# A change to a kernel

A Trainium2 kernel in Tile for eight cores. Each change is traced through the code before it is run; then its result is given, and at the end why.

## The inputs

From the reference program:

~~~python
D_MODEL = 2048
BATCH = 1
SEQ = 512
DEPTH = 1
ATT_HEADS = 8
ATT_HEAD_DIM = 128
ATT_WIDTH = ATT_HEADS * ATT_HEAD_DIM
DILATION_PATTERNS = ((128, 1), (512, 4), (2048, 16))
BLOCK = 128
MLSTM_HEADS = 4
MLSTM_HEAD_DIM = 256
MLSTM_WIDTH = MLSTM_HEADS * MLSTM_HEAD_DIM
MLSTM_CHUNK = 64
CONV_WIDTH = 4
NORM_EPS = 1e-6
IN_SPLITS = (ATT_WIDTH,) * 4 + (MLSTM_WIDTH,) * 5 + (2 * MLSTM_HEADS, D_MODEL, D_MODEL)
IN_COLS = sum(IN_SPLITS)
kernel_name = 'hybrid_dilated_attn_mlstm_block'
_drawn_inputs = setup_float32
def setup_float32(seed: int = 0) -> dict:
    key = jax.random.key(0)
    ks = jax.random.split(key, 16)
    nrm = jax.random.normal
    f32 = jnp.float32
    x = nrm(ks[0], (BATCH, SEQ, D_MODEL), f32)
    c = nrm(ks[1], (BATCH, D_MODEL), f32)
    norm_gain = 1.0 + 0.02 * nrm(ks[2], (DEPTH, D_MODEL), f32)
    w_ada = nrm(ks[3], (DEPTH, D_MODEL, 3 * D_MODEL), f32) * (0.5 * D_MODEL ** -0.5)
    b_ada = 0.02 * nrm(ks[4], (DEPTH, 3 * D_MODEL), f32)
    w_in = nrm(ks[5], (DEPTH, D_MODEL, IN_COLS), f32) * (D_MODEL ** -0.5)
    b_i = 0.1 * nrm(ks[6], (DEPTH, MLSTM_HEADS), f32)
    b_f = jnp.linspace(3.0, 6.0, MLSTM_HEADS, dtype=f32)[None] + 0.1 * nrm(ks[7], (DEPTH, MLSTM_HEADS), f32)
    b_gate_if = jnp.concatenate([b_i, b_f], axis=-1)
    conv_w = nrm(ks[8], (DEPTH, CONV_WIDTH, 2 * MLSTM_WIDTH), f32) * (CONV_WIDTH ** -0.5)
    conv_b = 0.02 * nrm(ks[9], (DEPTH, 2 * MLSTM_WIDTH), f32)
    mlstm_norm_gain = 1.0 + 0.02 * nrm(ks[10], (DEPTH, MLSTM_WIDTH), f32)
    w_proj_attn = nrm(ks[11], (DEPTH, ATT_WIDTH, D_MODEL), f32) * (ATT_WIDTH ** -0.5)
    w_proj_mlstm = nrm(ks[12], (DEPTH, MLSTM_WIDTH, D_MODEL), f32) * (MLSTM_WIDTH ** -0.5)
    w_out = nrm(ks[13], (DEPTH, D_MODEL, D_MODEL), f32) * (D_MODEL ** -0.5)
    final_gain = 1.0 + 0.02 * nrm(ks[14], (D_MODEL,), f32)
    return {'x': x, 'c': c, 'norm_gain': norm_gain, 'w_ada': w_ada, 'b_ada': b_ada, 'w_in': w_in,
            'b_gate_if': b_gate_if, 'conv_w': conv_w, 'conv_b': conv_b,
            'mlstm_norm_gain': mlstm_norm_gain, 'w_proj_attn': w_proj_attn,
            'w_proj_mlstm': w_proj_mlstm, 'w_out': w_out, 'final_gain': final_gain}
def setup_float32(seed=0):
    import zlib
    import numpy as np
    out = dict(_drawn_inputs(seed))
    spreads = {}
    factors = {'norm_gain': 8.0,
     'b_ada': 3.777,
     'conv_b': 200.0,
     'mlstm_norm_gain': 105.792,
     'final_gain': 19.955}
    for name, (base, spread) in spreads.items():
        noise = np.random.default_rng([zlib.crc32(name.encode()), seed]).standard_normal(out[name].shape)
        drawn = base * np.exp(spread * noise) if base else spread * noise
        out[name] = __import__('jax').numpy.asarray(drawn.astype(out[name].dtype))
    for name, factor in factors.items():
        out[name] = (out[name] * factor).astype(out[name].dtype)
    return out
def setup_inputs():
    return {k: jnp.asarray(v).astype(jnp.bfloat16) for k, v in setup_float32(0).items()}
~~~

## The kernel

This version passes the check below.

~~~python
import numpy as np
import concourse.bass as bass
from concourse import mybir
BF = mybir.dt.bfloat16
F32 = mybir.dt.float32
ACT = mybir.ActivationFunctionType
ALU = mybir.AluOpType
AX = mybir.AxisListType
GROUPS = [list(range(8))]
EPS = 1e-6
def input_shard_spec():
    return {}
def kernel(tc, ins, outs):
    nc = tc.nc
    import ml_dtypes
    ident_np = np.eye(128, dtype=np.float32)
    c_i = np.arange(512)[None, :]
    p_i = np.arange(128)[:, None]
    delta = 384 + p_i - c_i
    cnt = ((delta >= 0) & (delta <= 128)).astype(np.float32)
    cnt += ((delta >= 0) & (delta % 4 == 0)).astype(np.float32)
    cnt += ((delta >= 0) & (delta % 16 == 0)).astype(np.float32)
    lcnt = np.where(cnt > 0, np.log(np.maximum(cnt, 1.0)), -1e30).astype(np.float32)
    slopes = 2.0 ** (-np.arange(1, 9, dtype=np.float32))
    slopes_np = -np.broadcast_to(slopes.reshape(4, 1, 2), (4, 128, 2)).astype(np.float32)
    tri_np = (p_i <= np.arange(128)[None, :]).astype(ml_dtypes.bfloat16)
    c_identb = nc.inline_tensor(ident_np.astype(ml_dtypes.bfloat16), name="c_identb")
    c_identf = nc.inline_tensor(ident_np, name="c_identf")
    c_delta = nc.inline_tensor(delta.astype(np.float32), name="c_delta")
    c_lcnt = nc.inline_tensor(lcnt, name="c_lcnt")
    c_slope = nc.inline_tensor(np.ascontiguousarray(slopes_np), name="c_slope")
    c_tri = nc.inline_tensor(tri_np, name="c_tri")
    x, cvec, w_ada, w_in = ins["x"], ins["c"], ins["w_ada"], ins["w_in"]
    import contextlib
    st = contextlib.ExitStack()
    with st:
        cp = st.enter_context(tc.sbuf_pool(name="const", bufs=1))
        wp = st.enter_context(tc.sbuf_pool(name="wring", bufs=14))
        RS = [128, 16, 264]
        wk = st.enter_context(tc.sbuf_pool(name="work", bufs=2))
        ps = st.enter_context(tc.psum_pool(name="ps", bufs=5))
        pa = st.enter_context(tc.psum_pool(name="pa", bufs=3))
        big = []
        def load(out, in_, depth=3):
            d = nc.sync.dma_start(out=out, in_=in_)
            if len(big) >= depth:
                tc.add_manual_dep(
                    d.ins, big[-depth].ins.name,
                    mybir.DependencyInfo(mybir.DependencyClass.Sync, mybir.DependencyReason.DATA),
                    reason="queue depth")
            big.append(d)
            return d
        def small(out, in_):
            return nc.scalar.dma_start(out=out, in_=in_)
        ct = cp.tile([128, 16], BF, name="ct")
        identb = cp.tile([128, 128], BF, name="identb")
        prow = cp.tile([80, 128], BF, name="prow")
        wa_view = w_ada[0].rearrange("(p k) c -> p k c", p=128)
        xt, wa = [], []
        ET = mybir.EngineType
        def load_x(i):
            if i % 2 == 0:
                xh = wp.tile(RS, BF, name=f"xh{i}", tag="w")
                load_x.cur = xh[:].rearrange("p a b -> p (a b)")[:, 0:4096].rearrange("p (a b) -> p a b", a=2)
            load(load_x.cur[:, i % 2, :], x[0][i * 128:(i + 1) * 128, :], depth=3)
            xt.append(load_x.cur[:, i % 2, :])
        with tc.manual_schedule(engines={ET.SP, ET.Activation}):
            for i in range(3):
                load_x(i)
            small(identb[:], c_identb[:, :])
            small(ct[:], cvec[0].rearrange("(p k) -> p k", p=128))
            small(prow[0:16, :], ins["norm_gain"][0].rearrange("(a b) -> a b", b=128))
            small(prow[16:64, :], ins["b_ada"][0].rearrange("(a b) -> a b", b=128))
            small(prow[64:80, :], ins["final_gain"].rearrange("(a b) -> a b", b=128))
            pid = nc.partition_id()
            pair = nc.s_assert_within(pid >> 1, 0, 3)
            role = nc.s_assert_within(pid & 1, 0, 1)
            for i in range(2):
                t = wp.tile(RS, BF, name=f"wa{i}", tag="w")
                for hh in range(2):
                    load(t[:, hh * 8:(hh + 1) * 8, 0:256],
                         wa_view[:, hh * 8:(hh + 1) * 8, bass.ds(pid * 256 + i * 2048, 256)])
                wa.append(t)
            load_x(3)
        crow = cp.tile([6, 512], BF, name="crow")
        nc.gpsimd.memset(crow[:], 0.0)
        bif = cp.tile([128, 8], BF, name="bif")
        identf = cp.tile([128, 128], F32, name="identf")
        slope = cp.tile([128, 2], F32, name="slope")
        tri = cp.tile([128, 128], BF, name="tri")
        def mids():
            nc.sync.dma_start(out=slope[:], in_=c_slope[bass.ds(pair, 1), :, :].rearrange("a p c -> (a p) c"))
            for qk in range(2):
                nc.sync.dma_start(out=crow[0:4, qk * 256:(qk + 1) * 256],
                                  in_=ins["conv_w"][0][:, bass.ds(pair * 256 + qk * 1024, 256)])
                nc.sync.dma_start(out=crow[4:5, qk * 256:(qk + 1) * 256],
                                  in_=ins["conv_b"][:, bass.ds(pair * 256 + qk * 1024, 256)])
            nc.sync.dma_start(out=crow[5:6, 0:256], in_=ins["mlstm_norm_gain"][:, bass.ds(pair * 256, 256)])
            nc.sync.dma_start(out=bif[:], in_=ins["b_gate_if"][0:1, :].partition_broadcast(128))
            nc.sync.dma_start(out=tri[:], in_=c_tri[:, :])
            nc.sync.dma_start(out=identf[:], in_=c_identf[:, :])
        wv = w_in[0].rearrange("(kt p) c -> p kt c", p=128)
        offs = [pair * 256 + role * 4096,
                pair * 256 + 1024 + role * 4096,
                pair * 256 + 2048 + role * 4096,
                pair * 256 + 3072 + role * 4096,
                (pair * 512 + 9224) * (1 - role) + (pair * 256 + 8192) * role,
                (pair * 512 + 9480) * (1 - role) + (pair * 512 + 11528) * role,
                pair * 512 + 11272]
        offs[4] = pair * 512 + 9224 - role * (pair * 256 + 1032)
        offs[5] = pair * 512 + 9480 + role * 2048
        offs = [nc.s_assert_within(o, 0, 13320 - 256) for o in offs]
        pieces = []
        for j in range(7):
            t = wp.tile(RS, BF, name=f"win{j}", tag="w")
            if j == 1:
                mids()
            if j == 2:
                nc.sync.dma_start(out=t[:, :, 256:264], in_=wv[:, :, 9216:9224])
            n = 4 if j == 0 else 2
            for hh in range(n):
                load(t[:, hh * 16 // n:(hh + 1) * 16 // n, 0:256],
                     wv[:, hh * 16 // n:(hh + 1) * 16 // n, bass.ds(offs[j], 256)])
            pieces.append(t)
        wag = wp.tile(RS, BF, name="wag", tag="w")
        for hh in range(2):
            load(wag[:, hh * 8:(hh + 1) * 8, 0:256], wa_view[:, hh * 8:(hh + 1) * 8, bass.ds(pid * 256 + 4096, 256)])
        xmy = wk.tile([64, 2048], BF, name="xmy", tag="y", bufs=3)
        load(xmy[:], x[0][bass.ds(pid * 64, 64), :])
        wpa = ins["w_proj_attn"][0].rearrange("(kt p) c -> p kt c", p=128)
        wpm = ins["w_proj_mlstm"][0].rearrange("(kt p) c -> p kt c", p=128)
        wo = ins["w_out"][0].rearrange("(kt p) c -> p kt c", p=128)
        wproj, wout = [], []
        for j in range(8):
            t = wp.tile(RS, BF, name=f"wpr{j}", tag="w")
            load(t[:, 0:8, 0:256], wpa[:, :, j * 256:(j + 1) * 256])
            load(t[:, 8:16, 0:256], wpm[:, :, j * 256:(j + 1) * 256])
            wproj.append(t)
        for j in range(8):
            t = wp.tile(RS, BF, name=f"wou{j}", tag="w")
            for hh in range(2):
                load(t[:, hh * 8:(hh + 1) * 8, 0:256], wo[:, hh * 8:(hh + 1) * 8, j * 256:(j + 1) * 256])
            wout.append(t)
        ET = mybir.EngineType
        hT = cp.tile([128, 16, 512], BF, name="hT", tag="hT")
        ss = cp.tile([128, 8], F32, name="ss")
        rstd = cp.tile([128, 4], F32, name="rstd")
        neghalf = cp.tile([128, 4], F32, name="neghalf")
        pcol = cp.tile([128, 80], F32, name="pcol")
        b1 = cp.tile([128, 16], F32, name="b1")
        modsh = cp.tile([128, 4], F32, name="modsh")
        modall = cp.tile([128, 8, 4], F32, name="modall")
        modA = cp.tile([128, 16], F32, name="modA")
        modS = cp.tile([128, 16], F32, name="modS")
        junk = cp.tile([128, 1], F32, name="junk")
        ys, mss = [], []
        def sq(i, n):
            y = wk.tile([128, 2048], BF, name="y", tag="y", bufs=3)
            ms = wk.tile([128, 1], F32, name="ms", tag="ms", bufs=4)
            nc.scalar.activation(out=y[:, 0:n], in_=xt[i][:, 0:n], func=ACT.Square, accum_out=ss[:, i:i + 1])
            nc.vector.scalar_tensor_tensor(out=y[:, n:2048], in0=xt[i][:, n:2048], scalar=1.0,
                                           in1=xt[i][:, n:2048], op0=ALU.mult, op1=ALU.mult, accum_out=ss[:, 4 + i:5 + i])
            ys.append(y)
            mss.append(ms)
        def msq(i):
            ms = mss[i]
            nc.vector.tensor_tensor(out=ms[:], in0=ss[:, i:i + 1], in1=ss[:, 4 + i:5 + i], op=ALU.add)
            nc.vector.tensor_scalar(out=ms[:], in0=ms[:], scalar1=1.0 / 2048, scalar2=EPS,
                                    op0=ALU.mult, op1=ALU.add)
            nc.gpsimd.tensor_tensor(out=rstd[:, i:i + 1], in0=ms[:], in1=neghalf[:, 0:1], op=ALU.pow)
        def yy(i, n):
            nc.vector.tensor_scalar(out=ys[i][:, 0:n], in0=xt[i][:, 0:n], scalar1=rstd[:, i:i + 1], scalar2=None, op0=ALU.mult)
            if n < 2048:
                nc.scalar.activation(out=ys[i][:, n:2048], in_=xt[i][:, n:2048], func=ACT.Copy, scale=rstd[:, i:i + 1])
        tps = {}
        def tr(i):
            for g in range(4):
                tp = ps.tile([128, 4, 128], BF, name="tp", tag="mm")
                tps[(i, g)] = tp
                for k in range(4):
                    kt = g * 4 + k
                    nc.tensor.transpose(tp[:, k, :], ys[i][:, kt * 128:(kt + 1) * 128], identb[:])
        def ev(i):
            for g in range(4):
                dst = hT[:, g * 4:(g + 1) * 4, i * 128:(i + 1) * 128]
                if g % 2 == 0:
                    nc.vector.tensor_copy(dst, tps[(i, g)][:])
                else:
                    nc.scalar.copy(dst, tps[(i, g)][:])
        with tc.manual_schedule(engines={ET.PE, ET.Activation, ET.DVE, ET.Pool}):
            nc.gpsimd.memset(neghalf[:], -0.5)
            nc.scalar.activation(out=junk[:], in_=neghalf[:, 0:1], func=ACT.Tanh)
            sq(0, 1024)
            msq(0)
            sq(1, 1408)
            yy(0, 2048)
            tr(0)
            msq(1)
            ev(0)
            yy(1, 2048)
            sq(2, 1408)
            tr(1)
            msq(2)
            ev(1)
            yy(2, 2048)
            tr(2)
            pcol_ps = pa.tile([128, 80], BF, name="pcol_ps", tag="pa")
            nc.tensor.transpose(pcol_ps[:], prow[:], identb[0:80, 0:80])
            ev(2)
            nc.vector.tensor_copy(pcol[:], pcol_ps[:])
            nc.vector.tensor_scalar(out=b1[:], in0=pcol[:, 32:48], scalar1=1.0, scalar2=None, op0=ALU.add)
            mod_ps = pa.tile([128, 4], F32, name="mod_ps", tag="pa")
            for i in range(2):
                for m in range(2):
                    for k in range(16):
                        nc.tensor.matmul(mod_ps[:, i * 2 + m:i * 2 + m + 1], lhsT=wa[i][:, k, m * 128:(m + 1) * 128],
                                         rhs=ct[:, k:k + 1], start=(k == 0), stop=(k == 15))
            nc.vector.tensor_copy(modsh[:], mod_ps[:])
            with tc.collective(replica_groups=GROUPS, shared_outs=[modall[:]], sems=1) as cc:
                (r,) = cc.sems
                inc = cc.remote_dma_broadcast_einops(modall[:], modsh[:], remote_sem=r, repeat="R p f -> S p R f")
                sq(3, 1024)
                msq(3)
                yy(3, 1536)
                tr(3)
                ev(3)
                cc.wait_inc(r, inc, acquire=[modall[:]])
            nc.vector.tensor_tensor(out=modA[:].rearrange("p (r j) -> p r j", j=2), in0=modall[:, :, 2:4],
                                    in1=b1[:].rearrange("p (r j) -> p r j", j=2), op=ALU.add)
            nc.vector.tensor_tensor(out=modA[:], in0=modA[:], in1=pcol[:, 0:16], op=ALU.mult)
            nc.vector.tensor_tensor(out=modS[:].rearrange("p (r j) -> p r j", j=2), in0=modall[:, :, 0:2],
                                    in1=pcol[:, 16:32].rearrange("p (r j) -> p r j", j=2), op=ALU.add)
            for kt in range(16):
                if kt % 3 != 2:
                    nc.vector.tensor_scalar(out=hT[:, kt, :], in0=hT[:, kt, :], scalar1=modA[:, kt:kt + 1],
                                            scalar2=modS[:, kt:kt + 1], op0=ALU.mult, op1=ALU.add)
                else:
                    nc.scalar.activation(out=hT[:, kt, :], in_=hT[:, kt, :], func=ACT.Identity, scale=modA[:, kt:kt + 1],
                                         bias=modS[:, kt:kt + 1])
            ccol_ps = pa.tile([128, 4, 6], BF, name="ccol_ps", tag="pa")
            for i in range(4):
                nc.tensor.transpose(ccol_ps[:, i, :], crow[:, i * 128:(i + 1) * 128], identb[0:6, 0:6])
            ccol = cp.tile([128, 4, 6], F32, name="ccol")
            nc.vector.tensor_copy(ccol[:], ccol_ps[:])
        def projT(piece, c0):
            p = ps.tile([128, 512], F32, name="pj", tag="mm")
            for k in range(16):
                nc.tensor.matmul(p[:], lhsT=piece[:, k, c0:c0 + 128], rhs=hT[:, k, :], start=(k == 0), stop=(k == 15))
            return p
        def projN(piece, tt, n):
            p = ps.tile([128, n], F32, name="pn", tag="mm")
            for k in range(16):
                nc.tensor.matmul(p[:], lhsT=hT[:, k, tt * 128:(tt + 1) * 128], rhs=piece[:, k, 0:n],
                                 start=(k == 0), stop=(k == 15))
            return p
        u = cp.tile([128, 8, 2, 64], BF, name="u")
        gsh = cp.tile([128, 8, 6, 64], BF, name="gsh")
        def gate_tiles(lst):
            for slot, (pc, c0) in enumerate(lst):
                p = projT(pieces[pc], c0)
                nc.scalar.activation(out=gsh[:, :, slot, :], in_=p[:].rearrange("p (s t) -> p s t", t=64),
                                     func=ACT.Tanh, scale=0.5)
        with tc.If(role == 0) as cmp:
            with tc.sbuf_pool(name="attn", bufs=1) as ap, tc.sbuf_pool(name="attn2", bufs=2) as ap2:
                lcnt_t = ap.tile([128, 512], F32, name="lcnt")
                delta_t = ap.tile([128, 512], F32, name="delta")
                small(delta_t[:], c_delta[:, :])
                small(lcnt_t[:], c_lcnt[:, :])
                bias = []
                for h in range(2):
                    b = ap.tile([128, 512], F32, name=f"bias{h}")
                    nc.vector.scalar_tensor_tensor(out=b[:], in0=delta_t[:], scalar=slope[:, h:h + 1], in1=lcnt_t[:],
                                                   op0=ALU.mult, op1=ALU.add)
                    bias.append(b)
                qT, kT, sz = [], [], []
                for h in range(2):
                    t = ap.tile([128, 512], BF, name=f"qT{h}")
                    nc.scalar.copy(t[:], projT(pieces[0], h * 128)[:])
                    qT.append(t)
                for h in range(2):
                    t = ap.tile([128, 512], BF, name=f"kT{h}")
                    nc.scalar.copy(t[:], projT(pieces[1], h * 128)[:])
                    kT.append(t)
                vt = ap.tile([128, 4, 256], BF, name="vt")
                for tt in range(4):
                    nc.scalar.copy(vt[:, tt, :], projN(pieces[2], tt, 256)[:])
                PT = []
                for h in range(2):
                    pt = ap.tile([128, 4, 512], BF, name=f"PT{h}")
                    PT.append(pt)
                    for tt in range(4):
                        n = (tt + 1) * 128
                        sp = pa.tile([128, n], F32, name="sp", tag="pa")
                        nc.tensor.matmul(sp[:], lhsT=qT[h][:, tt * 128:(tt + 1) * 128], rhs=kT[h][:, 0:n],
                                         start=True, stop=True)
                        sm = ap2.tile([128, n], F32, name="sm", tag="sm")
                        nc.vector.scalar_tensor_tensor(out=sm[:], in0=sp[:], scalar=128.0 ** -0.5,
                                                       in1=bias[h][:, 512 - n:512], op0=ALU.mult, op1=ALU.add)
                        nm = ap2.tile([128, 1], F32, name="nm", tag="nm")
                        nc.vector.tensor_reduce(out=nm[:], in_=sm[:], axis=AX.X, op=ALU.max, negate=True)
                        pr = ap2.tile([128, n], BF, name="pr", tag="pr")
                        den = ap2.tile([128, 1], F32, name="den", tag="den")
                        nc.scalar.activation(out=pr[:], in_=sm[:], func=ACT.Exp, bias=nm[:], accum_out=den[:])
                        rd = ap2.tile([128, 1], F32, name="rd", tag="rd")
                        nc.vector.reciprocal(rd[:], den[:])
                        pn = ap2.tile([128, n], BF, name="pn2", tag="pn2")
                        nc.vector.tensor_scalar(out=pn[:], in0=pr[:], scalar1=rd[:], scalar2=0.5,
                                                op0=ALU.mult, op1=ALU.mult)
                        tp = pa.tile([128, tt + 1, 128], BF, name="ptp", tag="pa")
                        for s in range(tt + 1):
                            nc.tensor.transpose(tp[:, s, :], pn[:, s * 128:(s + 1) * 128], identb[:])
                        nc.vector.tensor_copy(pt[:, 0:tt + 1, tt * 128:(tt + 1) * 128], tp[:])
                for h in range(2):
                    p = projT(pieces[3], h * 128)
                    th = ap.tile([128, 512], BF, name=f"th{h}")
                    nc.scalar.activation(out=th[:], in_=p[:], func=ACT.Tanh, scale=0.5)
                    s = ap.tile([128, 512], BF, name=f"sz{h}")
                    nc.vector.scalar_tensor_tensor(out=s[:], in0=th[:], scalar=1.0, in1=p[:], op0=ALU.add, op1=ALU.mult)
                    sz.append(s)
                for h in range(2):
                    op = pa.tile([128, 512], F32, name="op", tag="pa")
                    for s in range(4):
                        nc.tensor.matmul(op[:, s * 128:512], lhsT=vt[:, s, h * 128:(h + 1) * 128],
                                         rhs=PT[h][:, s, s * 128:512], start=(s == 0), stop=(s == 3))
                    nc.vector.tensor_tensor(out=u[:, :, h, :], in0=op[:].rearrange("p (s t) -> p s t", t=64),
                                            in1=sz[h][:].rearrange("p (s t) -> p s t", t=64), op=ALU.mult)
                gate_tiles([(4, 0), (4, 128), (5, 0), (5, 128), (6, 0), (6, 128)])
        with cmp.Else():
            with tc.sbuf_pool(name="ml", bufs=1) as mp, tc.sbuf_pool(name="ml2", bufs=2) as mp2:
                nc.gpsimd.memset(gsh[:, :, 2:6, :], 0.0)
                hg = mp.tile([128, 2], F32, name="hg")
                nc.vector.tensor_scalar(out=hg[:].rearrange("p (a b) -> p a b", b=1), in0=ccol[:, 0:2, 5:6], scalar1=0.5,
                                        scalar2=None, op0=ALU.mult)
                ones1 = mp.tile([1, 128], F32, name="ones1")
                nc.gpsimd.memset(ones1[:], 1.0)
                onesr = mp.tile([1, 512], F32, name="onesr")
                nc.gpsimd.memset(onesr[:], 1.0)
                va = mp.tile([128, 4, 257], BF, name="va")
                nc.gpsimd.memset(va[:, :, 256:257], 1.0)
                qk = []
                def conv(i):
                    p = projT(pieces[i // 2], (i % 2) * 128)
                    acc = mp2.tile([128, 512], F32, name="acc", tag="acc")
                    nc.scalar.activation(out=acc[:], in_=p[:], func=ACT.Identity, scale=ccol[:, i, 3:4], bias=ccol[:, i, 4:5])
                    for d in range(1, 4):
                        nc.vector.scalar_tensor_tensor(out=acc[:, d:], in0=p[:, 0:512 - d], scalar=ccol[:, i, 3 - d:4 - d],
                                                       in1=acc[:, d:], op0=ALU.mult, op1=ALU.add)
                    th = mp2.tile([128, 512], BF, name="cth", tag="cth")
                    nc.scalar.activation(out=th[:], in_=acc[:], func=ACT.Tanh, scale=0.5)
                    t = mp.tile([128, 512], BF, name=f"qk{i}")
                    nc.vector.scalar_tensor_tensor(out=t[:], in0=th[:], scalar=1.0, in1=acc[:], op0=ALU.add, op1=ALU.mult)
                    qk.append(t)
                for i in range(4):
                    conv(i)
                ifs = mp.tile([128, 4, 8], F32, name="ifs")
                for tt in range(4):
                    p = projN(pieces[2], tt, 264)
                    nc.scalar.copy(va[:, tt, 0:256], p[:, 0:256])
                    nc.vector.tensor_tensor(out=ifs[:, tt, :], in0=p[:, 256:264], in1=bif[:], op=ALU.add)
                ig = mp.tile([128, 4], F32, name="ig")
                fg = mp.tile([128, 4], F32, name="fg")
                nc.vector.tensor_copy(ig[:].rearrange("p (a b) -> p a b", b=1), ifs[:, :, bass.ds(pair, 1)])
                nc.vector.tensor_copy(fg[:].rearrange("p (a b) -> p a b", b=1), ifs[:, :, bass.ds(pair + 4, 1)])
                ab = mp.tile([128, 4], F32, name="ab")
                nc.vector.scalar_tensor_tensor(out=ab[:], in0=fg[:], scalar=-1.0, in1=fg[:], op0=ALU.mult, op1=ALU.max)
                nc.scalar.activation(out=ab[:], in_=ab[:], func=ACT.Exp, scale=-1.0)
                nc.vector.tensor_scalar(out=ab[:], in0=ab[:], scalar1=1.0, scalar2=None, op0=ALU.add)
                nc.scalar.activation(out=ab[:], in_=ab[:], func=ACT.Ln)
                lf = mp.tile([128, 4], F32, name="lf")
                nc.vector.scalar_tensor_tensor(out=lf[:], in0=fg[:], scalar=0.0, in1=ab[:], op0=ALU.min, op1=ALU.subtract)
                to = mp.tile([128, 4, 256], BF, name="to")
                def oproj(tt):
                    p = projN(pieces[3], tt, 256)
                    nc.scalar.activation(out=to[:, tt, :], in_=p[:], func=ACT.Tanh, scale=0.5)
                lfr = pa.tile([1, 512], F32, name="lfr", tag="pa")
                igr = pa.tile([1, 512], F32, name="igr", tag="pa")
                for tt in range(4):
                    nc.tensor.transpose(lfr[:, tt * 128:(tt + 1) * 128], lf[:, tt:tt + 1], identf[:])
                for tt in range(4):
                    nc.tensor.transpose(igr[:, tt * 128:(tt + 1) * 128], ig[:, tt:tt + 1], identf[:])
                Br = mp.tile([1, 512], F32, name="Br")
                nc.vector.tensor_tensor_scan(Br[:], onesr[:], lfr[:], 0.0, ALU.mult, ALU.add)
                ar = mp.tile([1, 512], F32, name="ar")
                nc.vector.tensor_tensor(out=ar[:], in0=igr[:], in1=Br[:], op=ALU.subtract)
                nMr = mp.tile([1, 512], F32, name="nMr")
                nc.vector.tensor_tensor_scan(nMr[:], ar[:], ar[:], 0.0, ALU.max, ALU.max)
                nc.vector.tensor_scalar(out=nMr[:], in0=nMr[:], scalar1=-1.0, scalar2=None, op0=ALU.mult)
                er = Br
                nc.vector.tensor_tensor(out=er[:], in0=nMr[:], in1=Br[:], op=ALU.subtract)
                nc.scalar.activation(out=er[:], in_=er[:], func=ACT.Exp)
                nMp = pa.tile([128, 512], F32, name="nMp", tag="pa")
                nc.tensor.matmul(nMp[:], lhsT=ones1[:], rhs=nMr[:], start=True, stop=True)
                nMb = mp.tile([128, 512], F32, name="nMb")
                nc.scalar.copy(nMb[:], nMp[:])
                colp = pa.tile([128, 8], F32, name="colp", tag="pa")
                for tt in range(4):
                    nc.tensor.transpose(colp[:, tt:tt + 1], ar[:, tt * 128:(tt + 1) * 128], identf[0:1, 0:1])
                for tt in range(4):
                    nc.tensor.transpose(colp[:, 4 + tt:5 + tt], er[:, tt * 128:(tt + 1) * 128], identf[0:1, 0:1])
                col = mp.tile([128, 8], F32, name="col")
                nc.vector.tensor_copy(col[:, 0:4], colp[:, 0:4])
                nc.vector.tensor_scalar(out=col[:, 4:8], in0=colp[:, 4:8], scalar1=2.0, scalar2=None, op0=ALU.mult)
                for tt in range(4):
                    oproj(tt)
                W = []
                for s in range(4):
                    n = 512 - s * 128
                    dm = mp2.tile([128, n], F32, name="dm", tag="dm")
                    nc.vector.tensor_scalar(out=dm[:], in0=nMb[:, s * 128:512], scalar1=col[:, s:s + 1], scalar2=0.0,
                                            op0=ALU.add, op1=ALU.min)
                    D = mp2.tile([128, n], BF, name="D", tag="D")
                    nc.scalar.activation(out=D[:], in_=dm[:], func=ACT.Exp)
                    nc.vector.tensor_tensor(out=D[:, 0:128], in0=D[:, 0:128], in1=tri[:], op=ALU.mult)
                    sp = pa.tile([128, n], F32, name="sp2", tag="pa")
                    for e in range(2):
                        nc.tensor.matmul(sp[:], lhsT=qk[2 + e][:, s * 128:(s + 1) * 128], rhs=qk[e][:, s * 128:512],
                                         start=(e == 0), stop=(e == 1))
                    w = mp.tile([128, n], BF, name=f"W{s}")
                    nc.vector.scalar_tensor_tensor(out=w[:], in0=sp[:], scalar=1.0 / 64, in1=D[:], op0=ALU.mult, op1=ALU.mult)
                    W.append(w)
                r2 = mp.tile([128, 4], F32, name="r2")
                g = mp.tile([128, 4, 256], F32, name="g")
                bs = mp.tile([128, 4, 6], F32, name="bs")
                mv = mp.tile([128, 4, 2], F32, name="mv")
                for tt in range(4):
                    nump = pa.tile([128, 257], F32, name="nump", tag="pa")
                    for s in range(tt + 1):
                        nc.tensor.matmul(nump[:], lhsT=W[s][:, (tt - s) * 128:(tt - s + 1) * 128], rhs=va[:, s, :],
                                         start=(s == 0), stop=(s == tt))
                    nc.scalar.activation(out=r2[:, tt:tt + 1], in_=nump[:, 256:257], func=ACT.Abs, scale=2.0)
                    nc.vector.scalar_tensor_tensor(out=g[:, tt, :], in0=to[:, tt, :], scalar=1.0, in1=nump[:, 0:256],
                                                   op0=ALU.add, op1=ALU.mult)
                    nc.vector.bn_stats(bs[:, tt, :], g[:, tt, :])
                    nc.vector.bn_aggr(mv[:, tt, :], bs[:, tt, :])
                rv = mp.tile([128, 4], F32, name="rv")
                nc.vector.tensor_tensor(out=rv[:], in0=r2[:], in1=col[:, 4:8], op=ALU.max)
                nc.vector.reciprocal(rv[:], rv[:])
                t1 = mp.tile([128, 4], F32, name="t1")
                nc.vector.tensor_tensor(out=t1[:].rearrange("p (a b) -> p a b", b=1), in0=mv[:, :, 1:2],
                                        in1=rv[:].rearrange("p (a b) -> p a b", b=1), op=ALU.mult)
                nc.vector.tensor_tensor(out=t1[:], in0=t1[:], in1=rv[:], op=ALU.mult)
                nc.vector.tensor_scalar(out=t1[:], in0=t1[:], scalar1=EPS, scalar2=None, op0=ALU.add)
                nc.gpsimd.tensor_tensor(out=t1[:], in0=t1[:], in1=neghalf[:], op=ALU.pow)
                nc.vector.tensor_tensor(out=t1[:], in0=t1[:], in1=rv[:], op=ALU.mult)
                hz = mp.tile([128, 4, 256], BF, name="hz")
                for tt in range(4):
                    p = projN(pieces[4], tt, 256)
                    th = mp2.tile([128, 256], BF, name="zth", tag="zth")
                    nc.scalar.activation(out=th[:], in_=p[:], func=ACT.Tanh, scale=0.5)
                    sz = mp2.tile([128, 256], BF, name="szm", tag="szm")
                    nc.vector.scalar_tensor_tensor(out=sz[:], in0=th[:], scalar=1.0, in1=p[:], op0=ALU.add, op1=ALU.mult)
                    hn = mp2.tile([128, 256], BF, name="hn", tag="hn")
                    nc.vector.tensor_scalar(out=hn[:], in0=g[:, tt, :], scalar1=mv[:, tt, 0:1], scalar2=t1[:, tt:tt + 1],
                                            op0=ALU.subtract, op1=ALU.mult)
                    nc.vector.tensor_tensor(out=hz[:, tt, :], in0=hn[:], in1=sz[:], op=ALU.mult)
                for c in range(2):
                    tp = pa.tile([128, 512], BF, name="utp", tag="pa")
                    for tt in range(4):
                        nc.tensor.transpose(tp[:, tt * 128:(tt + 1) * 128], hz[:, tt, c * 128:(c + 1) * 128], identb[:])
                    nc.vector.tensor_scalar(out=u[:, :, c, :], in0=tp[:].rearrange("p (s t) -> p s t", t=64),
                                            scalar1=hg[:, c:c + 1], scalar2=None, op0=ALU.mult)
                gate_tiles([(5, 0), (5, 128)])
        uall = cp.tile([128, 8, 2, 64], BF, name="uall")
        with tc.collective(replica_groups=GROUPS, shared_outs=[uall[:]], sems=1) as cc:
            (r,) = cc.sems
            inc = cc.remote_dma_broadcast_einops(uall[:].rearrange("p r c t -> p r (c t)"),
                                                 u[:].rearrange("p s c t -> p s (c t)"),
                                                 remote_sem=r, rearrange="R p S f -> S p R f")
            cc.wait_inc(r, inc, acquire=[uall[:]])
        gall = cp.tile([128, 8, 6, 64], BF, name="gall")
        with tc.collective(replica_groups=GROUPS, shared_outs=[gall[:]], sems=1) as cc:
            (r,) = cc.sems
            inc = cc.remote_dma_broadcast_einops(gall[:].rearrange("p r c t -> p r (c t)"),
                                                 gsh[:].rearrange("p s c t -> p s (c t)"),
                                                 remote_sem=r, rearrange="R p S f -> S p R f")
            cc.wait_inc(r, inc, acquire=[gall[:]])
        mg_ps = pa.tile([128, 2], F32, name="mg_ps", tag="pa")
        for m in range(2):
            for k in range(16):
                nc.tensor.matmul(mg_ps[:, m:m + 1], lhsT=wag[:, k, m * 128:(m + 1) * 128], rhs=ct[:, k:k + 1],
                                 start=(k == 0), stop=(k == 15))
        mgsh = cp.tile([128, 2], F32, name="mgsh")
        nc.vector.tensor_copy(mgsh[:], mg_ps[:])
        xTm = cp.tile([128, 16, 64], BF, name="xTm")
        for g in range(2):
            tp = pa.tile([128, 8, 64], BF, name="xtp", tag="pa")
            for k in range(8):
                kt = g * 8 + k
                nc.tensor.transpose(tp[:, k, :], xmy[:, kt * 128:(kt + 1) * 128], identb[0:64, 0:64])
            nc.vector.tensor_copy(xTm[:, g * 8:(g + 1) * 8, :], tp[:])
        mgall = cp.tile([128, 8, 2], F32, name="mgall")
        with tc.collective(replica_groups=GROUPS, shared_outs=[mgall[:]], sems=1) as cc:
            (r,) = cc.sems
            inc = cc.remote_dma_broadcast_einops(mgall[:], mgsh[:], remote_sem=r, repeat="R p f -> S p R f")
            cc.wait_inc(r, inc, acquire=[mgall[:]])
        gcol = cp.tile([128, 16], F32, name="gcol")
        nc.vector.tensor_tensor(out=gcol[:].rearrange("p (r j) -> p r j", j=2), in0=mgall[:],
                                in1=pcol[:, 48:64].rearrange("p (r j) -> p r j", j=2), op=ALU.add)
        nc.vector.tensor_scalar(out=gcol[:], in0=gcol[:], scalar1=0.5, scalar2=None, op0=ALU.mult)
        late_t = wp.tile(RS, BF, name="late", tag="w")
        late = late_t[:].rearrange("p a b -> p (a b)")[:, 0:4096].rearrange("p (a b) -> p a b", b=1024)
        mT = late[:, 0, :].rearrange("p (a b) -> p a b", b=64)
        for q in range(4):
            ya = ps.tile([128, 4, 64], F32, name="ya", tag="mm")
            yb = ps.tile([128, 4, 64], F32, name="yb", tag="mm")
            for which, yp in ((0, ya), (1, yb)):
                for d in range(4):
                    dt = q * 4 + d
                    w = wproj[dt // 2]
                    c0 = (dt % 2) * 128
                    for k in range(8):
                        nc.tensor.matmul(yp[:, d, :], lhsT=w[:, which * 8 + k, c0:c0 + 128],
                                         rhs=uall[:, 2 * (k // 2) + which, k % 2, :], start=(k == 0), stop=(k == 7))
            gf = gall[:].rearrange("p r c t -> p (r c t)")
            mm = wk.tile([128, 3, 256], F32, name="mm3", tag="y", bufs=3)
            nc.vector.scalar_tensor_tensor(out=mm[:, 0, :], in0=gf[:, q * 768:q * 768 + 256], scalar=1.0,
                                           in1=ya[:].rearrange("p a b -> p (a b)"), op0=ALU.add, op1=ALU.mult)
            nc.vector.scalar_tensor_tensor(out=mm[:, 1, :], in0=gf[:, q * 768 + 256:q * 768 + 512], scalar=1.0,
                                           in1=yb[:].rearrange("p a b -> p (a b)"), op0=ALU.add, op1=ALU.mult)
            m1 = mm[:, 0, :].rearrange("p (a b) -> p a b", b=64)
            m2 = mm[:, 1, :].rearrange("p (a b) -> p a b", b=64)
            nc.vector.tensor_tensor(out=mT[:, q * 4:(q + 1) * 4, :], in0=m1, in1=m2, op=ALU.add)
        onec = cp.tile([128, 1], BF, name="onec")
        nc.vector.memset(onec[:], 1.0)
        ssp = pa.tile([128, 1], F32, name="ssp", tag="pa")
        wf = late[:, 1, :].rearrange("p (a b) -> p a b", b=64)
        sq = late[:, 2, :].rearrange("p (a b) -> p a b", b=64)
        for q in range(4):
            op = ps.tile([128, 4, 64], F32, name="opj", tag="mm")
            for d in range(4):
                dt = q * 4 + d
                w = wout[dt // 2]
                c0 = (dt % 2) * 128
                for k in range(16):
                    nc.tensor.matmul(op[:, d, :], lhsT=w[:, k, c0:c0 + 128], rhs=mT[:, k, :], start=(k == 0), stop=(k == 15))
            rr = wk.tile([128, 4, 64], F32, name="rr", tag="y", bufs=3)
            nc.vector.tensor_tensor(out=rr[:], in0=op[:], in1=gcol[:, q * 4:(q + 1) * 4].broadcast_to([128, 4, 64]) if False else gcol[:, q * 4:(q + 1) * 4].unsqueeze(2).to_broadcast([128, 4, 64]), op=ALU.mult)
            nc.vector.tensor_tensor(out=rr[:], in0=rr[:], in1=xTm[:, q * 4:(q + 1) * 4, :], op=ALU.add)
            nc.scalar.activation(out=sq[:, q * 4:(q + 1) * 4, :], in_=rr[:], func=ACT.Square)
            nc.vector.tensor_tensor(out=wf[:, q * 4:(q + 1) * 4, :], in0=rr[:], in1=pcol[:, 64 + q * 4:64 + (q + 1) * 4].unsqueeze(2).to_broadcast([128, 4, 64]), op=ALU.mult)
        for half in range(2):
            for dt in range(16):
                nc.tensor.matmul(ssp[half * 64:(half + 1) * 64, :], lhsT=sq[:, dt, :], rhs=onec[:], start=(dt == 0), stop=(dt == 15))
        rs = cp.tile([128, 1], F32, name="rs")
        nc.vector.tensor_scalar(out=rs[:], in0=ssp[:], scalar1=1.0 / 2048, scalar2=EPS, op0=ALU.mult, op1=ALU.add)
        nc.gpsimd.tensor_tensor(out=rs[:], in0=rs[:], in1=neghalf[:, 0:1], op=ALU.pow)
        fin = late[:, 3, :]
        for g in range(2):
            tp = ps.tile([128, 4, 128], BF, name="ftp", tag="mm")
            for half in range(2):
                for k in range(4):
                    dt = half * 8 + g * 4 + k
                    nc.tensor.transpose(tp[half * 64:(half + 1) * 64, k, :], wf[:, dt, :], identb[:])
            if g == 0:
                nc.vector.tensor_scalar(out=fin[:, 0:512], in0=tp[:].rearrange("p a b -> p (a b)"), scalar1=rs[:], scalar2=None, op0=ALU.mult)
            else:
                nc.scalar.activation(out=fin[:, 512:1024], in_=tp[:].rearrange("p a b -> p (a b)"), func=ACT.Copy, scale=rs[:])
        every = cp.tile([128, 8, 1024], BF, name="every", tag="hT")
        with tc.collective(replica_groups=GROUPS, shared_outs=[every[:]], sems=1) as cc:
            (r,) = cc.sems
            inc = cc.remote_dma_broadcast_einops(every[:], fin, remote_sem=r, repeat="R p f -> S p R f")
            cc.wait_inc(r, inc, acquire=[every[:]])
        ov = outs[0][0].rearrange("(r t) (h f) -> h t r f", t=64, h=2)
        nc.sync.dma_start(out=ov[0], in_=every[0:64, :, :])
        nc.scalar.dma_start(out=ov[1], in_=every[64:128, :, :])
~~~

## The check

Each version is built for the chip and then run in the instruction-level simulator with its race detector on. The run must end, and the outputs must be finite and agree with the reference within bounds. A version can fail by a data race, a semaphore race, a deadlock, NaN or inf, wrong values, a read of memory that it has not written, or a refusal by the build. The simulator fills memory that was never written with NaN and refuses most reads of bytes that still belong to an earlier tile. Tile gives a tile its slot at its first write; tiles of one tag take their slots in the order in which the code first writes them, while other ready work may be reordered; a deadlock over slots is found when the kernel is built.

## Change 1, to the kernel above

~~~diff
--- before.py
+++ after.py
@@ -26,7 +26,6 @@
     tri_np = (p_i <= np.arange(128)[None, :]).astype(ml_dtypes.bfloat16)
     c_identb = nc.inline_tensor(ident_np.astype(ml_dtypes.bfloat16), name="c_identb")
     c_identf = nc.inline_tensor(ident_np, name="c_identf")
-    c_delta = nc.inline_tensor(delta.astype(np.float32), name="c_delta")
     c_lcnt = nc.inline_tensor(lcnt, name="c_lcnt")
     c_slope = nc.inline_tensor(np.ascontiguousarray(slopes_np), name="c_slope")
     c_tri = nc.inline_tensor(tri_np, name="c_tri")
@@ -88,6 +87,7 @@
         identf = cp.tile([128, 128], F32, name="identf")
         slope = cp.tile([128, 2], F32, name="slope")
         tri = cp.tile([128, 128], BF, name="tri")
+        lcnt_t = cp.tile([128, 512], F32, name="lcnt", tag="uall")
         def mids():
             nc.sync.dma_start(out=slope[:], in_=c_slope[bass.ds(pair, 1), :, :].rearrange("a p c -> (a p) c"))
             for qk in range(2):
@@ -99,6 +99,7 @@
             nc.sync.dma_start(out=bif[:], in_=ins["b_gate_if"][0:1, :].partition_broadcast(128))
             nc.sync.dma_start(out=tri[:], in_=c_tri[:, :])
             nc.sync.dma_start(out=identf[:], in_=c_identf[:, :])
+            nc.sync.dma_start(out=lcnt_t[:], in_=c_lcnt[:, :])
         wv = w_in[0].rearrange("(kt p) c -> p kt c", p=128)
         offs = [pair * 256 + role * 4096,
                 pair * 256 + 1024 + role * 4096,
@@ -111,17 +112,18 @@
         offs[5] = pair * 512 + 9480 + role * 2048
         offs = [nc.s_assert_within(o, 0, 13320 - 256) for o in offs]
         pieces = []
-        for j in range(7):
-            t = wp.tile(RS, BF, name=f"win{j}", tag="w")
-            if j == 1:
-                mids()
-            if j == 2:
-                nc.sync.dma_start(out=t[:, :, 256:264], in_=wv[:, :, 9216:9224])
-            n = 4 if j == 0 else 2
-            for hh in range(n):
-                load(t[:, hh * 16 // n:(hh + 1) * 16 // n, 0:256],
-                     wv[:, hh * 16 // n:(hh + 1) * 16 // n, bass.ds(offs[j], 256)])
-            pieces.append(t)
+        with tc.manual_schedule(engines={ET.SP}):
+            for j in range(7):
+                t = wp.tile(RS, BF, name=f"win{j}", tag="w")
+                if j == 1:
+                    mids()
+                if j == 2:
+                    nc.sync.dma_start(out=t[:, :, 256:264], in_=wv[:, :, 9216:9224])
+                n = 4 if j == 0 else 2
+                for hh in range(n):
+                    load(t[:, hh * 16 // n:(hh + 1) * 16 // n, 0:256],
+                         wv[:, hh * 16 // n:(hh + 1) * 16 // n, bass.ds(offs[j], 256)])
+                pieces.append(t)
         wag = wp.tile(RS, BF, name="wag", tag="w")
         for hh in range(2):
             load(wag[:, hh * 8:(hh + 1) * 8, 0:256], wa_view[:, hh * 8:(hh + 1) * 8, bass.ds(pid * 256 + 4096, 256)])
@@ -202,24 +204,29 @@
             tr(1)
             msq(2)
             ev(1)
+            mod_ps = pa.tile([128, 4], F32, name="mod_ps", tag="pa")
+            def gemv(i):
+                for m in range(2):
+                    for k in range(16):
+                        nc.tensor.matmul(mod_ps[:, i * 2 + m:i * 2 + m + 1], lhsT=wa[i][:, k, m * 128:(m + 1) * 128],
+                                         rhs=ct[:, k:k + 1], start=(k == 0), stop=(k == 15))
+            gemv(0)
             yy(2, 2048)
             tr(2)
+            gemv(1)
             pcol_ps = pa.tile([128, 80], BF, name="pcol_ps", tag="pa")
             nc.tensor.transpose(pcol_ps[:], prow[:], identb[0:80, 0:80])
             ev(2)
             nc.vector.tensor_copy(pcol[:], pcol_ps[:])
             nc.vector.tensor_scalar(out=b1[:], in0=pcol[:, 32:48], scalar1=1.0, scalar2=None, op0=ALU.add)
-            mod_ps = pa.tile([128, 4], F32, name="mod_ps", tag="pa")
-            for i in range(2):
-                for m in range(2):
-                    for k in range(16):
-                        nc.tensor.matmul(mod_ps[:, i * 2 + m:i * 2 + m + 1], lhsT=wa[i][:, k, m * 128:(m + 1) * 128],
-                                         rhs=ct[:, k:k + 1], start=(k == 0), stop=(k == 15))
             nc.vector.tensor_copy(modsh[:], mod_ps[:])
             with tc.collective(replica_groups=GROUPS, shared_outs=[modall[:]], sems=1) as cc:
                 (r,) = cc.sems
                 inc = cc.remote_dma_broadcast_einops(modall[:], modsh[:], remote_sem=r, repeat="R p f -> S p R f")
                 sq(3, 1024)
+                warm_ps = pa.tile([128, 512], F32, name="warm_ps", tag="pa")
+                for _ in range(5):
+                    nc.tensor.matmul(warm_ps[:], lhsT=identb[:], rhs=xt[0][:, 0:512], start=True, stop=True)
                 msq(3)
                 yy(3, 1536)
                 tr(3)
@@ -262,10 +269,9 @@
                                      func=ACT.Tanh, scale=0.5)
         with tc.If(role == 0) as cmp:
             with tc.sbuf_pool(name="attn", bufs=1) as ap, tc.sbuf_pool(name="attn2", bufs=2) as ap2:
-                lcnt_t = ap.tile([128, 512], F32, name="lcnt")
                 delta_t = ap.tile([128, 512], F32, name="delta")
-                small(delta_t[:], c_delta[:, :])
-                small(lcnt_t[:], c_lcnt[:, :])
+                nc.gpsimd.iota(delta_t[:], [[-1, 512]], base=384, channel_multiplier=1,
+                               allow_small_or_imprecise_dtypes=True)
                 bias = []
                 for h in range(2):
                     b = ap.tile([128, 512], F32, name=f"bias{h}")
@@ -460,7 +466,7 @@
                     nc.vector.tensor_scalar(out=u[:, :, c, :], in0=tp[:].rearrange("p (s t) -> p s t", t=64),
                                             scalar1=hg[:, c:c + 1], scalar2=None, op0=ALU.mult)
                 gate_tiles([(5, 0), (5, 128)])
-        uall = cp.tile([128, 8, 2, 64], BF, name="uall")
+        uall = cp.tile([128, 8, 2, 64], BF, name="uall", tag="uall")
         with tc.collective(replica_groups=GROUPS, shared_outs=[uall[:]], sems=1) as cc:
             (r,) = cc.sems
             inc = cc.remote_dma_broadcast_einops(uall[:].rearrange("p r c t -> p r (c t)"),
~~~

### Trace

1. The diff, hunk by hunk.
 - `c_delta` disappears as an inline DRAM tensor.
 - `lcnt_t` `[128, 512]` F32 moves to pool `cp` (bufs=1) under `tag="uall"`.
 - `mids()` gains one SP DMA from `c_lcnt` into `lcnt_t`.
 - The seven `win` loads and `mids()` go inside `tc.manual_schedule(engines={ET.SP})`.
 - `mod_ps` (tag `pa`, 3 bufs) is created before `pcol_ps`. Its matmuls become `gemv(0)` after `ev(1)` and `gemv(1)` after `tr(2)`.
 - `warm_ps` `[128, 512]` F32, tag `pa`, takes five matmuls that read `identb` and `xt[0]`.
 - In the role-0 branch `delta_t` is filled by `nc.gpsimd.iota`, and the two ACT DMAs go.
 - `uall` gets `tag="uall"`.

2. Names. `ET` is bound by the first `ET = mybir.EngineType`, ahead of the new region. `delta` is still used in numpy for `cnt`. A reader of `c_delta` would now fail, but its only reader, `small(delta_t[:], c_delta[:, :])`, is removed. `lcnt_t` is a name of the enclosing function and is bound before `mids` runs at `j == 1`. `mod_ps` is bound before `gemv(0)`. All names resolve.

3. Manual order on SP. The order is win0 in 4 loads, then `mids()`, win1 in 2 loads, the 8-column DMA and 2 loads of win2, and so on to win6. Can one of these wait for something that needs a later SP instruction? Ring `w` has 14 slots. xh0, xh2, wa0 and wa1 take 4, and win0 to win6 make 11, so none waits for a release. The depth edges point to loads three earlier on the same queue. `crow` waits for `nc.gpsimd.memset(crow[:], 0.0)`, which depends on nothing. `slope`, `bif`, `tri`, `identf` and `lcnt_t` are first uses of their slots. No cycle arises.

4. Ring `w` beyond the region. wag is 12, wpr0 is 13, wpr1 is 14, and wpr2 needs a slot that one of the earlier tiles frees. xh0 holds x rows for i = 0 and 1, and its last reader is now the warm matmul instead of `yy(1, 2048)`. Could SP stall at wpr2 while the warm matmul needs SP? The warm matmul needs `xt[0]` and `identb`, both loaded in the first manual region, and PE's place after gemv(1) and the pcol transpose. Those need wa1, ct and prow, all issued before wpr2. `sq(3)` needs x3, also issued earlier. `xmy`, first of tag `y`, precedes wpr0. wpr2 is only delayed.

5. PE order with `gemv(0)` in the middle. It is tr(0), tr(1), gemv(0), tr(2), gemv(1), pcol, warm, tr(3). Ring `mm` has 5 slots. tr(0) takes 4; tr(1) takes the fifth and then waits for ev(0), which stands before `yy(1, 2048)` on DVE. tr(2) waits for ev(1), placed before gemv(0) in the code, and neither ev(0) nor ev(1) needs a gemv result. gemv(0) waits only for wa0 and ct. No wait turns back on itself.

6. PSUM tag `pa`. First writes go in the order mod_ps, pcol_ps, warm_ps, which fills all 3 slots. ccol_ps is fourth and needs mod_ps (read by the `modsh` copy), pcol_ps (read by the `pcol` copy) or warm_ps (no reader). All three end before ccol_ps in the code. `modsh` is copied before the collective opens, so it waits for nothing in warm. Inside a branch the ring cycles as before. The pools hold 5 + 3 = 8 banks, unchanged.

7. Accumulation in mod_ps. The columns are i*2+m = 0 and 1 in gemv(0), 2 and 3 in gemv(1). Does the gap between the two calls let `start` damage columns 0 and 1? The Trainium skill's PSUM page says a `first_mm` matmul clears written-bits over the bank and quadrants, but not data. Each group runs k = 0 to 15 before the next opens, so when column 2 starts, columns 0 and 1 are closed and keep their values. The transposes of tr(2) write other banks. All four columns are written before `nc.vector.tensor_copy(modsh[:], mod_ps[:])`.

8. Warm matmuls. lhsT is `identb` `[128, 128]` bf16, rhs is `xt[0][:, 0:512]` bf16, and the output is 512 fp32 = 2048 B, one bank. The operands are legal. Each has `start=True, stop=True`, so each overwrites. The five writes are by one engine, and the PSUM page says matmuls start and complete in program order. No reader consumes the result. PE work already stood inside this collective in `tr(3)`.

9. The iota. At partition p, column c it gives 384 + p - c. For p=0, c=0 that is 384; for p=127, c=0 it is 511; for p=0, c=511 it is -127. This equals numpy's `delta = 384 + p_i - c_i`, and integers of that size are exact in fp32. The target is SBUF, which GpSimd may write, and the Trainium skill's GPSIMD page assigns iota to that engine. The flag covers the float dtype. DVE's read in `bias` is a tracked cross-engine dependency. Column order therefore still matches `lcnt`.

10. Bytes of `lcnt_t`. `c_lcnt` is `[128, 512]` F32, 2048 B per partition, and the DMA writes the whole tile ahead of the branch. uall is 8*2*64*2 = 2048 B, so the shared slot does not grow, and `ap` loses 2048 B. Space does not get tighter.

11. Sharing the slot of uall. lcnt_t is first written in `mids`, uall at its collective, so the order of first writes is plain. lcnt_t's only readers are the two `bias` operations in the role-0 branch. Is the release sound when only one branch reads it? win6 is a local parallel: `pieces[6]` is read only in the role-0 branch (`(6, 0), (6, 128)`), and a later ring tile, by count of tiles likely the 25th, wou4, reuses its slot afterwards. The release follows the whole conditional.

12. The remote part. Can a fast core send `u` into a slow core's uall while that core still computes `bias` from lcnt_t? Causality through data does not forbid it, since u depends on peers only through modall. `every` on `hT` proves little here, because that send already follows data from all cores. What must close it is the collective itself: `shared_outs=[uall[:]]` declares the destination as written on the receiver, and a collective has ready signals for which peers wait. Tile makes the tile's first write wait for the release of the slot's earlier tile, so the receiver's ready signal comes after its `bias` reads. No unsignalled write is left, and no cycle arises: bias needs only slope, delta and lcnt, none from the uall exchange.

13. Removed waits. The two ACT DMAs took only their own completions with them. The new DMA's completion is awaited by DVE in `bias`, and on role-1 cores by the slot's release.

14. Weighing. No fault was met in schedule, PSUM, values or space. The riskiest access is the remote write into the slot lcnt_t held, closed by `shared_outs=[uall[:]]` together with the tag's release. The second is the later release of xh0, closed by the early loads of its new reader's inputs. The forecast is a pass, with the residual doubt on how the collective's readiness follows a recycled slot.

Verdict before the run: it passes the check (chance of passing: 87 in 100).

### Result

The version passed the check.

## Why change 1 passed

A near version deadlocked:

~~~text
concourse.bass_interp.DeadlockException: Deadlock detected!
Tile y_265 (needed by I-267, InstActivation from kernel.py::162) is waiting for a slot of tag 'y' (without tag= or offset=, a tile's tag is its name) of pool 'work' (bufs=3); all of that tag's slots are held by lcnt_152, xmy_193, y_258.
Tile wpr2_201 (needed by I-202, InstDMACopy from kernel.py::44) is waiting for a slot of tag 'w' of pool 'wring' (bufs=14); all of that tag's slots are held by wa0_138, wa1_141, wag_190, win0_155, win1_160, win2_173, win3_177, win4_180, win5_183, win6_186, wpr0_195, wpr1_198, xh0_114, xh2_117.
[cut]
~~~

From that version to this one:

~~~diff
--- before.py
+++ after.py
@@ -88,5 +88,5 @@
         slope = cp.tile([128, 2], F32, name="slope")
         tri = cp.tile([128, 128], BF, name="tri")
-        lcnt_t = wk.tile([128, 512], F32, name="lcnt", tag="y", bufs=3)
+        lcnt_t = cp.tile([128, 512], F32, name="lcnt", tag="uall")
         def mids():
             nc.sync.dma_start(out=slope[:], in_=c_slope[bass.ds(pair, 1), :, :].rearrange("a p c -> (a p) c"))
@@ -467,5 +467,5 @@
                                             scalar1=hg[:, c:c + 1], scalar2=None, op0=ALU.mult)
                 gate_tiles([(5, 0), (5, 128)])
-        uall = cp.tile([128, 8, 2, 64], BF, name="uall")
+        uall = cp.tile([128, 8, 2, 64], BF, name="uall", tag="uall")
         with tc.collective(replica_groups=GROUPS, shared_outs=[uall[:]], sems=1) as cc:
             (r,) = cc.sems
~~~

The easiest place to break was where the preloaded `lcnt_t` lives. Its only readers are the two `bias` operations inside `tc.If(role == 0)`, so its slot stays held until that conditional is done.

The near version put it in tag `y` with `bufs=3`. The message shows the slots held by `lcnt_152`, `xmy_193` and `y_258`, with `y_265` waiting at an activation, which is `sq(1, 1408)`. `xmy` is read only by the late `xTm` transposes. `y_258` is the tile of `sq(0, 1024)`, released only after `yy(0, 2048)` and `tr(0)`. The manual order puts `sq(1, 1408)` before both, so its first write can never get a slot. `wpr2_201` waits behind that: `xh0` still has to serve `yy(1, 2048)`.

In the kernel above, `xmy`, y0 and y1 fill the three slots, and `sq(2, 1408)` comes after `tr(0)`.

The line that keeps this version right is `lcnt_t = cp.tile([128, 512], F32, name="lcnt", tag="uall")`. The next tile of that tag is `uall`, written after the conditional, and `bias` needs nothing from that exchange.

The stated check says that a slot is taken at a tile's first write; the message shows that it stays held while the tile still has accesses to come.

On a chip. No chip run of this version is shown, and a pass in the simulator leaves that open.

The trace in hindsight. The forecast was right. Steps 10 to 12 decided it: equal sizes of 2048 B, release after the conditional, and no dependence of `bias` on the uall exchange. Step 11's pairing of `wou4` with the slot of `win6` is a count of tiles in order; no printed line names that slot. Step 12's claim that the ready signal follows the release of the old tile rests on unprinted collective code. The pass bears on the second doubt only, and only for the simulator: no deadlock and no reported race on the shared slot. It does not show which slot `wou4` took. Step 4's count, with `wpr2` as the first tile past 14 slots, agrees with the message's list.

To carry over. When a constant is preloaded into a shared tag, check that its last reader comes before the tag's next first write needs the slot, counting the tiles that a manual order keeps live together.
